# Recurrent token mixer with gated convolution, followed by a convolutional feed-forward block

A Trainium2 kernel in Tile, and a series of changes to it. Each change is traced through the code, then its result is given.

`mixer` handles 1024 tokens as two halves for the projections and four quarters for the recurrence, with four chunks of 64 tokens in each quarter. `elementwise` builds scaled keys and queries in `l8` tiles, `scores`, `inverses`, `keys` and `merge` prepare each quarter's triangular systems, and `chunk` carries the state through `w.R` and accumulates outputs in the PSUM tile `Y`. TensorE does the projections with weights and activations split into high and low parts, while VectorE, ScalarE and GpSimd do the elementwise work. A second phase runs `ffn_up`, `norm_ffn` and `ffn_down`. Every tile in SBUF or PSUM takes a slot of its tag at its first write, in code order, and tracked reads and writes order the engines.

## The inputs

The reference program's inputs, by name, type and shape:

~~~text
x: float32 [1, 1024, 1024]
w_in_first: float32 [1024, 2720]
mu_first: float32 [1696]
w_in_rest: float32 [0, 1024, 2752]
mu_rest: float32 [0, 1728]
vres_v0: float32 [0, 512]
vres_up: float32 [0, 32, 512]
decay_w0: float32 [1, 512]
decay_up: float32 [1, 32, 512]
iclr_a0: float32 [1, 512]
iclr_up: float32 [1, 32, 512]
gate_up: float32 [1, 96, 512]
k_k: float32 [1, 512]
k_a: float32 [1, 512]
r_k: float32 [1, 8, 64]
lnx_g: float32 [1, 512]
lnx_b: float32 [1, 512]
cconv_w: float32 [1, 31, 512]
cconv_b: float32 [1, 512]
cln_g: float32 [1, 512]
cln_b: float32 [1, 512]
w_out: float32 [1, 1024, 1024]
norm_pre_mix: float32 [1, 1024]
norm_post_mix: float32 [1, 1024]
norm_pre_ffn: float32 [1, 1024]
norm_post_ffn: float32 [1, 1024]
ffn_up: float32 [1, 1024, 5632]
ffn_conv_w: float32 [1, 3, 5632]
ffn_conv_b: float32 [1, 5632]
ffn_down: float32 [1, 2816, 1024]
~~~

## The kernel

This version passes the check below.

~~~python
import math
from contextlib import ExitStack, contextmanager
from types import SimpleNamespace
import numpy as np
import concourse.bacc as bacc
import concourse.bass as bass
import concourse.mybir as mybir
import concourse.tile as tile
from concourse.bass_utils import run_bass_kernel_spmd
F32 = mybir.dt.float32
F32R = mybir.dt.float32r
BF16 = mybir.dt.bfloat16
AF = mybir.ActivationFunctionType
ALU = mybir.AluOpType
AX = mybir.AxisListType
PSUM = bass.MemoryType.PSUM
DRAM = bass.MemoryType.DRAM
P = 128
SEQ = 1024
D = 1024
KT = D // P
HALF = 512
QUARTER = 256
CH = 64
NCH = QUARTER // CH
NH = 8
D_RWKV = 512
D_CONV = 512
W_LORA = 32
A_LORA = 32
G_LORA = 96
CONV_W = 31
D_FF = 2816
FT = D_FF // P
GLU = 2 * D_CONV
RMS_EPS = 1e-6
LN_EPS = 1e-5
GN_EPS = 64e-5
DECAY = math.exp(-0.5)
POOL_LO = 0
WB = (2, 2, 2)
BUFS = {"rk": 4, "v": 2, "wa": 1, "gd": 1, "pt": 6, "l8": 5, "d": 1, "cb": 5, "r": 3,
        "bvg": 2, "y": 1, "mixr": 1, "co": 6, "c": 4, "cacc": 1, "t2": 2}
PRIO = {"rwkv": 1000, "norm": 200000, "conv": 300000, "proj": 400000}
PARAMS = [
    ("mu_r", 4), ("mu_k", 4), ("mu_v", 4), ("mu_wa", 1), ("mu_g", 1),
    ("k_k", 4), ("k_a", 4), ("r_k", 4), ("lnx_g", 4), ("lnx_b", 4),
    ("w0", 4), ("a0", 4), ("cb", 4), ("cln_g", 4), ("cln_b", 4),
    ("pre_mix", 8), ("pre_ffn", 8), ("cw", 4 * CONV_W),
    ("fw", 3 * 2 * FT), ("fb", 2 * FT),
]
POFF = {}
_o = 0
for _n, _c in PARAMS:
    POFF[_n] = _o
    _o += _c
NPAR = _o
CONSTS = [("ident", 128), ("blk", 128), ("mask", 65), ("scan", 256)]
COFF = {}
_o = 0
for _n, _c in CONSTS:
    COFF[_n] = (_o, _o + _c)
    _o += _c
NCONST = _o
def constants():
    c = np.zeros((P, NCONST), np.float32)
    def put(name, v):
        c[:, COFF[name][0]:COFF[name][1]] = v
    i = np.arange(P)
    put("ident", np.eye(P))
    put("blk", (i[:, None] // 64) == (i[None, :] // 64))
    put("mask", (i[:, None] % CH) <= np.arange(-1, CH)[None, :])
    put("scan", (np.arange(QUARTER) % CH != 0)[None, :])
    return c
class Trunk:
    def __init__(self, ctx, tc, a):
        self.ctx, self.tc, self.nc, self.a = ctx, tc, tc.nc, a
        self.at = dict(PRIO)
        self.n = self.nw = 0
        self.pool_lo = 0
    def nm(self, s):
        self.n += 1
        return f"{s}_{self.n}"
    @contextmanager
    def stream(self, name):
        old, self.tc.cur_priority = self.tc.cur_priority, self.at[name]
        yield
        self.at[name], self.tc.cur_priority = self.tc.cur_priority, old
    def bank(self, tag="pb"):
        return self.psum.tile([P, 512], F32, tag=tag, bufs=self.banks[tag], name=self.nm(tag))
    def tl(self, tag, shape, dt=F32):
        return self.mix.tile(shape, dt, tag=tag, bufs=BUFS[tag], name=self.nm(tag))
    def par(self, name, j, n=P):
        c = POFF[name] + j
        return self.params[:n, c:c + 1]
    def con(self, name):
        return self.const[:, COFF[name][0]:COFF[name][1]]
    def mm(self, out, lhsT, rhs, start=True, stop=True, skip=False):
        return self.nc.tensor.matmul(out, lhsT, rhs, start=start, stop=stop, skip_group_check=skip)
    def after(self, i, first):
        self.tc.add_manual_dep(
            i.ins, first.ins.name,
            mybir.DependencyInfo(mybir.DependencyClass.NoSync, mybir.DependencyReason.DATA),
            reason="the bank's first matmul clears it")
    def transpose(self, out, in_, n=P):
        self.nc.tensor.transpose(out, in_, self.con("ident")[:n, :n])
    def rstd(self, out, ssum, scale, eps, tag="var"):
        n = out.shape[1]
        v = self.small.tile([P, 8], F32, tag=tag, name=self.nm("var"))
        self.nc.vector.tensor_scalar(v[:, :n], ssum, scale, eps, ALU.mult, ALU.add)
        self.nc.gpsimd.tensor_tensor(out, v[:, :n], self.mhalf[:, :n], ALU.pow)
    def split(self, hi, lo, src, pool=False):
        self.nc.scalar.copy(hi, src)
        eng = self.nc.gpsimd if pool else self.nc.vector
        eng.tensor_tensor(lo, src, hi.bitcast(F32), ALU.subtract)
    def weight(self, src, shape):
        with self.tc.high_priority():
            raw = self.wp.tile(shape, F32, tag="wr", bufs=WB[0], name=self.nm("wr"))
            self.nc.sync.dma_start(raw, src)
            hi = self.wp.tile(shape, F32R, tag="wh", bufs=WB[1], name=self.nm("wh"))
            lo = self.wp.tile(shape, F32R, tag="wl", bufs=WB[2], name=self.nm("wl"))
            self.nw += 1
            self.split(hi, lo, raw, self.nw % 4 < self.pool_lo)
        return hi, lo
    def setup(self):
        nc, tc, ctx, a = self.nc, self.tc, self.ctx, self.a
        pool = lambda name, **kw: ctx.enter_context(tc.tile_pool(name=name, bufs=1, **kw))
        self.cp = pool("const")
        self.small = ctx.enter_context(tc.tile_pool(name="small", bufs=6))
        self.wp = ctx.enter_context(tc.tile_pool(name="wp", bufs=1))
        self.hp = ctx.enter_context(tc.tile_pool(name="hp", bufs=2 * KT))
        self.dp = pool("dram", space=DRAM)
        cp = self.cp
        self.params = cp.tile([P, NPAR], F32, name="params")
        nc.sync.dma_start(self.params, a["params"])
        self.const = cp.tile([P, NCONST], F32, name="const")
        nc.sync.dma_start(self.const, a["consts"])
        self.mhalf = cp.tile([P, 8], F32, name="mhalf")
        nc.gpsimd.memset(self.mhalf, -0.5)
        self.mixd = self.dp.tile([SEQ, D], F32, name="mixd")
        self.x1d = self.dp.tile([SEQ, D], F32, name="x1d")
        self.ssq = cp.tile([P, 8, 4], F32, name="ssq")
    def setup_mixer(self, ctx):
        nc, tc, a = self.nc, self.tc, self.a
        pool = lambda name, bufs=1: ctx.enter_context(tc.tile_pool(name=name, bufs=bufs))
        cp = pool("mconst")
        self.mix = pool("mix")
        self.psum = ctx.enter_context(tc.tile_pool(name="psum", bufs=1, space=PSUM))
        self.banks = {"pb": 2, "pn": 1, "pe": 2}
        self.xs = [self.psum.tile([P, 512], F32, name=f"xs{g}") for g in range(2)]
        self.Y = self.psum.tile([P, 512], F32, name="Y")
        self.lora = cp.tile([P, 2, D_RWKV], F32, name="lora")
        nc.sync.dma_start(self.lora, a["lora"])
        n = POFF["k_k"]
        self.omu = cp.tile([P, n], F32, name="omu")
        nc.vector.tensor_scalar(self.omu, self.params[:, :n], -1.0, 1.0, ALU.mult, ALU.add)
        ka = POFF["k_a"]
        self.hw0 = cp.tile([P, 8], F32, name="hw0")
        nc.vector.tensor_scalar(self.hw0, self.params[:, POFF["w0"]:POFF["w0"] + 8], 0.5, None, ALU.mult)
        self.ka = cp.tile([P, 8], F32, name="ka")
        ka = self.params[:, POFF["k_a"]:POFF["k_a"] + 4]
        nc.vector.tensor_scalar(self.ka[:, 0:4], ka, 0.5, None, ALU.mult)
        nc.vector.tensor_scalar(self.ka[:, 4:8], ka, -0.5, 1.0, ALU.mult, ALU.add)
        self.hcw = cp.tile([P, 4 * CONV_W], F32, name="hcw")
        nc.vector.tensor_scalar(self.hcw, self.params[:, POFF["cw"]:POFF["cw"] + 4 * CONV_W], 0.5, None, ALU.mult)
        self.carry = cp.tile([P, n], F32, name="carry")
        self.ccarry = cp.tile([P, 4, CONV_W - 1], F32, name="ccarry")
    def channels(self, rows, gname, hs, toks):
        nc = self.nc
        n = len(rows) * P
        per = 512 // n
        for k0 in range(0, KT, per):
            ps = self.bank("pn")
            for i in range(per):
                k = k0 + i
                for t, row in enumerate(rows):
                    o = (k % 4) * P
                    self.transpose(ps[:, i * n + t * P:i * n + (t + 1) * P], row[k // 4][:, o:o + P])
            for i in range(per):
                g = self.par(gname, k0 + i)
                hi, lo = hs[k0 + i]
                pv = ps[:, i * n:(i + 1) * n]
                nc.scalar.activation(hi[:, toks], pv, AF.Copy, scale=g)
                nc.vector.scalar_tensor_tensor(lo[:, toks], pv, g, hi[:, toks].bitcast(F32), ALU.mult, ALU.subtract)
    def pairs(self, what):
        return [tuple(self.hp.tile([P, HALF], F32R, tag="h", name=self.nm(what)) for _ in range(2))
                for _ in range(KT)]
    def norm_rows(self, h, rows):
        nc = self.nc
        for t, row in enumerate(rows):
            rs = slice(h * HALF + t * P, h * HALF + (t + 1) * P)
            ss = self.small.tile([P, 4], F32, tag="ss", name=self.nm("ss"))
            for j in range(2):
                nc.sync.dma_start(row[j], self.a["x"][rs, j * 512:(j + 1) * 512])
                junk = self.tl("pt", [P, 512])
                nc.scalar.activation(junk, row[j], AF.Square, accum_out=ss[:, j:j + 1])
            nc.vector.tensor_tensor(ss[:, 2:3], ss[:, 0:1], ss[:, 1:2], ALU.add)
            self.rstd(ss[:, 3:4], ss[:, 2:3], 1.0 / D, RMS_EPS)
            for j in range(2):
                nc.scalar.activation(row[j], row[j], AF.Copy, scale=ss[:, 3:4])
    def project(self, src, m, hs):
        ps = self.bank()
        for j in range(2):
            wh, wl = self.weight(src[j], [P, 4, m])
            for kk in range(4):
                hi, lo = hs[4 * j + kk]
                first, last = j == 0 and kk == 0, j == 1 and kk == 3
                self.mm(ps[:m], wh[:, kk], hi, start=first, stop=False)
                self.mm(ps[:m], wh[:, kk], lo, start=False, stop=False)
                self.mm(ps[:m], wl[:, kk], hi, start=False, stop=last)
        return ps
    def shift(self, ps, out, mu, h, n=P):
        nc = self.nc
        m = self.params[:n, mu:mu + 1]
        with self.tc.high_priority():
            nc.scalar.activation(out, ps[:n], AF.Copy, scale=self.omu[:n, mu:mu + 1])
            if h == 1:
                nc.vector.scalar_tensor_tensor(
                    out[:, 0:1], self.carry[:n, mu:mu + 1], m, out[:, 0:1], ALU.mult, ALU.add)
            else:
                nc.vector.tensor_copy(self.carry[:n, mu:mu + 1], ps[:n, HALF - 1:HALF])
            nc.vector.scalar_tensor_tensor(
                out[:, 1:], ps[:n, :HALF - 1], m, out[:, 1:], ALU.mult, ALU.add)
    def wa_in(self, h, hs, st):
        nc = self.nc
        ps = self.project(self.a["w_wa"], 64, hs)
        wa = self.tl("wa", [64, HALF])
        self.shift(ps, wa, POFF["mu_wa"], h, 64)
        nc.scalar.activation(wa[:W_LORA], wa[:W_LORA], AF.Tanh)
        st["wa"] = wa
    def gate_in(self, h, hs, st):
        nc = self.nc
        ps = self.project(self.a["w_g"], G_LORA, hs)
        g = self.tl("gd", [G_LORA, HALF])
        self.shift(ps, g, POFF["mu_g"], h, G_LORA)
        nc.scalar.activation(g, g, AF.Tanh, scale=0.5)
        nc.vector.tensor_scalar(g, g, 0.5, 0.5, ALU.mult, ALU.add)
        st["g"] = g
    def rkv_in(self, h, hs, st, name):
        name, pp = name
        j = "rkv".index(name)
        t = self.tl("v" if name == "v" else "rk", [P, 2, HALF])
        for l in range(2):
            i = 4 * j + 2 * pp + l
            self.shift(self.project(self.a["w_in"][i], P, hs), t[:, l], POFF["mu_r"] + i, h)
        st[name, pp] = t
    def glu_in(self, h, hs, st, i):
        nc, a = self.nc, self.a
        ps2 = self.project(a["w_in"][16 + i], P, hs)
        c = self.tl("c", [P, CONV_W - 1 + HALF])
        with self.tc.high_priority():
            nc.scalar.activation(c[:, CONV_W - 1:], ps2, AF.Tanh, scale=0.5)
        ps1 = self.project(a["w_in"][12 + i], P, hs)
        if h == 0:
            nc.gpsimd.memset(c[:, :CONV_W - 1], 0.0)
        else:
            nc.gpsimd.tensor_copy(c[:, :CONV_W - 1], self.ccarry[:, i])
        with self.tc.high_priority():
            nc.vector.scalar_tensor_tensor(c[:, CONV_W - 1:], c[:, CONV_W - 1:], 1.0, ps1, ALU.add, ALU.mult)
        if h == 0:
            nc.gpsimd.tensor_copy(self.ccarry[:, i], c[:, HALF:])
        st["c", i] = c
    def conv(self, st, i):
        nc = self.nc
        c, co = st["c", i], self.tl("co", [P, HALF])
        st["co", i] = co
        w = lambda j: self.hcw[:, i * CONV_W + j:i * CONV_W + j + 1]
        nc.scalar.activation(co, c[:, :HALF], AF.Identity, scale=w(0), bias=self.par("cb", i))
        for j in range(1, CONV_W):
            nc.vector.scalar_tensor_tensor(co, c[:, j:j + HALF], w(j), co, ALU.mult, ALU.add)
    def conv_norm(self, st):
        nc = self.nc
        co = [st["co", i] for i in range(4)]
        for t in range(4):
            sl = slice(t * P, (t + 1) * P)
            ps = self.bank("pn")
            for i in range(4):
                self.transpose(ps[:, i * P:(i + 1) * P], co[i][:, sl])
            bs = self.small.tile([P, 6], F32, tag="cs", name=self.nm("bs"))
            nc.vector.bn_stats(bs, ps)
            mv = self.small.tile([P, 4], F32, tag="cs", name=self.nm("mv"))
            nc.vector.bn_aggr(mv[:, 0:2], bs)
            self.rstd(mv[:, 2:3], mv[:, 1:2], 1.0, LN_EPS, "cv")
            xn = self.tl("t2", [P, D_CONV])
            nc.vector.tensor_scalar(xn, ps, mv[:, 0:1], mv[:, 2:3], ALU.subtract, ALU.mult)
            ps = self.bank("pn")
            for i in range(4):
                self.transpose(ps[:, i * P:(i + 1) * P], xn[:, i * P:(i + 1) * P])
            for i in range(4):
                nc.scalar.activation(co[i][:, sl], ps[:, i * P:(i + 1) * P], AF.Silu,
                                     bias=self.par("cln_b", i), scale=self.par("cln_g", i))
    def elementwise(self, q, st):
        nc = self.nc
        off = (q % 2) * QUARTER
        tok = slice(off, off + QUARTER)
        w3 = lambda t: t.rearrange("p l (c t) -> p l c t", c=NCH)
        flat = lambda t: t.rearrange("p l t -> p (l t)")
        temp = lambda: self.tl("pt", [P, 2, QUARTER])
        halves = [slice(l * QUARTER, (l + 1) * QUARTER) for l in range(2)]
        w = SimpleNamespace(off=off, st=st, GD=[], bon=[], R=[], CB=[], bv=[])
        w.GE = self.small.tile([P, NCH, NH], F32, tag="GE", bufs=2, name=self.nm("GE"))
        w.AR, w.BK = (self.tl("l8", [P, 4, NCH, 2, CH]) for _ in range(2))
        kks = []
        for pp in range(2):
            k, kk = st["k", pp][:, :, tok], temp()
            ss = self.bank("pe")
            for l in range(2):
                nc.scalar.activation(kk[:, l], k[:, l], AF.Square, scale=self.par("k_k", 2 * pp + l))
            self.mm(ss, self.con("blk"), flat(kk))
            nc.vector.tensor_scalar(flat(kk), ss, 1e-24, None, ALU.max)
            kks.append(kk)
        for kk in kks:
            nc.scalar.activation(kk, kk, AF.Ln)
        for kk in kks:
            nc.scalar.activation(kk, kk, AF.Exp, scale=-0.5)
        for pp in range(2):
            r, k = (st[n, pp][:, :, tok] for n in "rk")
            ar, bk = w.AR[:, 2 * pp:2 * pp + 2], w.BK[:, 2 * pp:2 * pp + 2]
            kk, sg, aa, e = kks[pp], temp(), temp(), temp()
            wf, av = self.bank("pe"), self.bank("pe")
            for l in range(2):
                p = 2 * pp + l
                cs = slice(p * P, (p + 1) * P)
                so = halves[l]
                self.mm(wf[:, so], self.lora[:W_LORA, 0, cs], st["wa"][:W_LORA, tok])
                self.mm(av[:, so], self.lora[W_LORA:64, 0, cs], st["wa"][W_LORA:, tok])
                nc.scalar.activation(sg[:, l], wf[:, so], AF.Tanh, bias=self.hw0[:, p:p + 1], scale=0.5)
                nc.scalar.activation(aa[:, l], av[:, so], AF.Tanh, bias=self.hw0[:, 4 + p:5 + p], scale=0.5)
            nc.vector.tensor_scalar(flat(sg), flat(sg), 1.0, None, ALU.add)
            for l in range(2):
                nc.vector.tensor_tensor_scan(sg[:, l], self.con("scan"), sg[:, l], 0.0, ALU.mult, ALU.add)
                nc.vector.scalar_tensor_tensor(kk[:, l], k[:, l], self.par("k_k", 2 * pp + l), kk[:, l],
                                               ALU.mult, ALU.mult)
            nc.scalar.activation(e, sg, AF.Exp, scale=-0.5 * DECAY)
            nc.scalar.activation(sg, sg, AF.Exp, scale=0.5 * DECAY)
            nc.vector.tensor_tensor(ar[:, :, :, 0, 1:], w3(kk)[:, :, :, 1:], w3(e)[:, :, :, :CH - 1], ALU.mult)
            nc.gpsimd.tensor_copy(ar[:, :, :, 0, 0:1], w3(kk)[:, :, :, 0:1])
            nc.vector.tensor_tensor(ar[:, :, :, 1, :], w3(r), w3(e), ALU.mult)
            gd = self.small.tile([P, 2 * NCH], F32, tag="gd", bufs=4, name=self.nm("gd"))
            last = w3(e)[:, :, :, CH - 1]
            nc.scalar.copy(gd.rearrange("p (l c) -> p l c", l=2), last)
            for hd in range(2):
                nc.scalar.copy(w.GE[64:128, :, 4 * pp + hd:4 * pp + hd + 3:2],
                               last[64 * hd:64 * hd + 64].rearrange("p l c -> p c l"))
            nc.vector.scalar_tensor_tensor(flat(kk), flat(aa), 1.0, flat(kk), ALU.add, ALU.mult)
            nc.vector.scalar_tensor_tensor(bk[:, :, :, 1, :], w3(kk), -0.5, w3(sg), ALU.mult, ALU.mult)
            for l in range(2):
                p = 2 * pp + l
                nc.scalar.activation(aa[:, l], aa[:, l], AF.Identity,
                                     bias=self.ka[:, 4 + p:5 + p], scale=self.ka[:, p:p + 1])
            nc.vector.tensor_tensor(aa, aa, k, ALU.mult)
            nc.vector.tensor_tensor(bk[:, :, :, 0, :], w3(aa), w3(sg), ALU.mult)
            for l in range(2):
                nc.vector.scalar_tensor_tensor(aa[:, l], r[:, l], self.par("r_k", 2 * pp + l), aa[:, l],
                                               ALU.mult, ALU.mult)
            w.GD.append(gd)
            w.bon.append(aa)
        return w
    def scores(self, w, j):
        nc = self.nc
        AR, BK = w.AR, w.BK
        if j == 0:
            w.L = self.tl("l8", [P, NCH * NH, CH])
        Lq = w.L
        mask = lambda o: self.con("mask")[:, o:o + CH].unsqueeze(1).broadcast_to([P, 4, CH])
        for c in (2 * j, 2 * j + 1):
            CB = self.tl("cb", [P, NH, 2, CH])
            w.CB.append(CB)
            for hd in range(2):
                hp = slice(64 * hd, 64 * hd + 64)
                ps = self.bank("pe")
                for p in range(4):
                    self.mm(ps[:, p * P:(p + 1) * P], BK[hp, p, c].rearrange("p a t -> p (a t)"),
                            AR[hp, p, c].rearrange("p a t -> p (a t)"))
                pv = ps.rearrange("p (u a t) -> p u a t", u=4, a=2)
                us = slice(c * NH + hd, (c + 1) * NH, 2)
                nc.vector.tensor_tensor(Lq[:, us], pv[:, :, 0], mask(0), ALU.mult)
                nc.vector.tensor_tensor(CB[:, hd::2, 0], pv[:, :, 1], mask(1), ALU.mult)
    def keys(self, w):
        nc = self.nc
        for pp in range(2):
            bv = w.BK[:, 2 * pp:2 * pp + 2].rearrange("p l c a t -> p (l c) (a t)")
            ge = w.GD[pp].unsqueeze(2).broadcast_to([P, 2 * NCH, 2 * CH])
            nc.vector.tensor_tensor(bv, bv, ge, ALU.mult)
        for c in range(NCH):
            ps = self.bank("pe")
            for p in range(4):
                self.transpose(ps[:, p * P:(p + 1) * P], w.BK[:, p, c].rearrange("p a t -> p (a t)"))
            nc.scalar.copy(w.CB[c][:, :, 1], ps.rearrange("p (h t) -> p h t", h=NH))
    def bonus(self, w):
        nc = self.nc
        st, off = w.st, w.off
        for j in range(2):
            bo = self.bank("pe")
            b = self.tl("bvg", [P, 4, P])
            for pp in range(2):
                self.mm(bo[:, pp * 256:(pp + 1) * 256], self.con("blk"), w.bon[pp][:, :, j * P:(j + 1) * P])
            for pp in range(2):
                nc.vector.tensor_tensor(b[:, 2 * pp:2 * pp + 2],
                                        bo[:, pp * 256:(pp + 1) * 256].rearrange("p (l t) -> p l t", l=2),
                                        st["v", pp][:, :, off + j * P:off + (j + 1) * P], ALU.mult)
            w.bv.append(b)
    def inverses(self, w):
        nc = self.nc
        Lq = w.L
        w.D = Dq = self.tl("d", [P, 32, 32])
        for b in range(2):
            s = slice(64 + 32 * b, 96 + 32 * b)
            w.mark = nc.vector.transpose(Dq[s], Lq[s, :, 32 * b:32 * b + 32].rearrange("p u t -> p t u"))
        dv = Dq[64:128]
        nc.gpsimd.memset(dv.rearrange("p i j -> p (i j)")[:, ::33], 1.0)
        for j in range(1, 31):
            n = 31 - j
            tmp = self.small.tile([P, 256], F32, tag="sub", bufs=1, name=self.nm("sub"))
            tv = tmp[64:128, :n * j].rearrange("p (i c) -> p i c", i=n)
            nc.gpsimd.tensor_tensor(tv, dv[:, j + 1:, j:j + 1].broadcast_to([64, n, j]),
                                    dv[:, j:j + 1, :j].broadcast_to([64, n, j]), ALU.mult)
            nc.gpsimd.tensor_tensor(dv[:, j + 1:, :j], dv[:, j + 1:, :j], tv, ALU.add)
    def merge(self, w):
        nc = self.nc
        Lq, Dq = w.L, w.D
        w.RT = RT = self.tl("l8", [P, NCH * NH, CH])
        nc.gpsimd.memset(RT[32:64, :, 0:32], 0.0)
        for b in range(2):
            s = slice(64 + 32 * b, 96 + 32 * b)
            o = slice(32 * b, 32 * b + 32)
            nc.vector.transpose(RT[o, :, o].rearrange("p u i -> p i u"), Dq[s])
        nc.vector.transpose(RT[64:96, :, 0:32].rearrange("p u j -> p j u"), Dq[64:96].rearrange("p i j -> p j i"))
        for hf in range(2):
            ps = self.bank("pe")
            for u in range(16):
                g = 16 * hf + u
                self.mm(ps[32:64, u * 32:(u + 1) * 32], Lq[64:96, g, 32:64], RT[64:96, g, 0:32])
            nc.scalar.copy(Dq[32:64, 16 * hf:16 * hf + 16], ps[32:64].rearrange("p (u t) -> p u t", u=16))
            ps = self.bank("pe")
            for u in range(16):
                g = 16 * hf + u
                self.mm(ps[0:32, u * 32:(u + 1) * 32], Dq[32:64, g], RT[32:64, g, 32:64])
            nc.scalar.copy(RT[0:32, 16 * hf:16 * hf + 16, 32:64], ps[0:32].rearrange("p (u t) -> p u t", u=16))
        lv = Lq.rearrange("p (c q d) t -> p d q c t", c=NCH, q=4)
        rv = RT.rearrange("p (c q d) t -> p d q c t", c=NCH, q=4)
        for hd in range(2):
            hp = slice(64 * hd, 64 * hd + 64)
            for l in range(2):
                ls = slice(2 * l, 2 * l + 2)
                nc.scalar.copy(lv[64:128, hd, ls], w.AR[hp, ls, :, 0])
                nc.scalar.copy(rv[64:128, hd, ls], w.AR[hp, ls, :, 1])
    def values(self, w, c):
        R = w.R[c]
        ps = self.bank("pe")
        for p in range(4):
            self.transpose(ps[0:64, p * P:(p + 1) * P],
                           w.st["v", p // 2][:, p % 2, w.off + c * CH:w.off + (c + 1) * CH])
        self.nc.scalar.copy(R[0:64], ps[0:64].rearrange("p (h t) -> p h t", h=NH))
    def recurrence(self, w, c, mixr, last):
        nc = self.nc
        Lq, RT, R, CB, Y = w.L, w.RT, w.R[c], w.CB[c], self.Y
        yr = slice(64 * (c % 2), 64 * (c % 2) + 64)
        heads = lambda t: t.rearrange("p (h t) -> p h t", t=CH)
        if not last:
            nxt = self.tl("r", [P, NH, CH])
            if c == NCH - 1:
                self.R = nxt
            else:
                w.R.append(nxt)
        first = None
        for g in range(2):
            hs = range(4 * g, 4 * g + 4)
            gs = slice(4 * g, 4 * g + 4)
            xs = self.xs[g]
            o = lambda h, b=0: slice(b + (h % 4) * CH, b + (h % 4 + 1) * CH)
            for h in hs:
                self.mm(xs[0:64, o(h)], Lq[:, c * NH + h], R[:, h])
            for h in hs:
                i = self.mm(Y[yr, h * CH:(h + 1) * CH], RT[64:128, c * NH + h], R[64:128, h],
                            start=first is None, stop=False, skip=True)
                if first is None:
                    first = i
                else:
                    self.after(i, first)
            XG = self.small.tile([P, 4, CH], F32, tag="XG", bufs=2, name=self.nm("XG"))
            nc.scalar.copy(XG[0:64], heads(xs[0:64, 0:256]))
            if not last:
                nc.gpsimd.tensor_tensor(XG[64:128], R[64:128, gs],
                                        w.GE[64:128, c, gs].unsqueeze(2).broadcast_to([64, 4, CH]), ALU.mult)
            for h in hs:
                self.mm(xs[64:128, o(h)], RT[0:64, c * NH + h], XG[0:64, h % 4])
            nc.scalar.copy(R[64:128, gs], heads(xs[64:128, 0:256]))
            if not last:
                for h in hs:
                    self.mm(xs[64:128, o(h, 256)], CB[:, h, 1], R[:, h])
                nc.vector.tensor_tensor(nxt[64:128, gs], heads(xs[64:128, 256:512]), XG[64:128], ALU.add)
            for h in hs:
                self.mm(Y[yr, h * CH:(h + 1) * CH], CB[:, h, 0], R[:, h], start=False, stop=True, skip=True)
        if c % 2 == 0:
            return
        j = c // 2
        y = self.tl("y", [P, NH, CH])
        nc.scalar.copy(y, heads(Y))
        y2 = self.bank("pe")
        s = self.small.tile([P, 3, NH], F32, tag="gn", name=self.nm("gn"), bufs=3)
        bc = lambda t: t.unsqueeze(2).broadcast_to([P, NH, CH])
        nc.vector.tensor_reduce(s[:, 0], y, AX.X, ALU.add)
        nc.vector.tensor_scalar(s[:, 0], s[:, 0], -1.0 / CH, None, ALU.mult)
        nc.vector.tensor_tensor(y, y, bc(s[:, 0]), ALU.add)
        nc.scalar.activation(heads(y2), y, AF.Square)
        nc.vector.tensor_reduce(s[:, 1], heads(y2), AX.X, ALU.add)
        self.rstd(s[:, 2], s[:, 1], 1.0 / CH, GN_EPS, "gv")
        nc.vector.tensor_tensor(y, y, bc(s[:, 2]), ALU.mult)
        ps, gp = self.bank("pe"), self.bank("pe")
        yv = y.rearrange("p h t -> p (h t)")
        ts = slice(w.off + j * P, w.off + (j + 1) * P)
        for p in range(4):
            o = slice(p * P, (p + 1) * P)
            self.transpose(ps[:, o], yv[:, o])
        for p in range(4):
            o = slice(p * P, (p + 1) * P)
            self.mm(gp[:, o], self.lora[:G_LORA, 1, o], w.st["g"][:, ts])
        ms = mixr[:, :, ts]
        for p in range(4):
            nc.scalar.activation(ms[:, p], ps[:, p * P:(p + 1) * P], AF.Identity,
                                 bias=self.par("lnx_b", p), scale=self.par("lnx_g", p))
        nc.vector.tensor_tensor(ms, ms, w.bv[j], ALU.add)
        nc.vector.tensor_tensor(ms, ms, gp.rearrange("p (a t) -> p a t", a=4), ALU.mult)
    def rows_project(self, acts, src, nk, tags, evac):
        for ch in range(2):
            pss = [self.bank(t) for t in tags]
            for k in range(nk):
                wh, wl = self.weight(src[ch, k], [P, 512])
                hi, lo = acts[k]
                for t in range(4):
                    s = slice(t * P, (t + 1) * P)
                    self.mm(pss[t], hi[:, s], wh, start=k == 0, stop=False)
                    self.mm(pss[t], hi[:, s], wl, start=False, stop=False)
                    self.mm(pss[t], lo[:, s], wh, start=False, stop=k == nk - 1)
            for t in range(4):
                evac(t, ch, pss[t])
    def w_out(self, h, mixr, co):
        nc = self.nc
        if h == 0:
            acts = self.pairs("m")
        else:
            acts = []
            for tags in (("l8", "l8"), ("l8", "l8")):
                two = [self.tl(n, [P, 4, HALF], F32R) for n in tags]
                acts += [tuple(b[:, k] for b in two) for k in range(4)]
        for k in range(KT):
            self.split(*acts[k], mixr[:, k] if k < 4 else co[k - 4])
        def evac(ch, pss):
            for b, ps in enumerate(pss):
                o = self.tl("t2", [P, 512])
                with self.tc.high_priority():
                    nc.vector.tensor_copy(o, ps)
                    for t in range(2):
                        tt = 4 * h + 2 * b + t
                        c = slice(t * 256, (t + 1) * 256)
                        nc.scalar.activation(ps[:, c], ps[:, c], AF.Square, accum_out=self.ssq[:, tt, ch:ch + 1])
                r = h * HALF + b * 256
                nc.sync.dma_start(
                    self.mixd[r:r + 256, ch * 256:(ch + 1) * 256].rearrange("(t p) c -> p t c", t=2),
                    o.rearrange("p (t c) -> p t c", t=2))
        for ch in range(4):
            pss = [self.bank(), self.bank()]
            first = [None, None]
            for k2 in range(KT // 2):
                wh, wl = self.weight(self.a["w_out"][ch, k2], [P, 2, 256])
                for kk in range(2):
                    k = 2 * k2 + kk
                    hi, lo = acts[k]
                    for t in range(4):
                        s = slice(t * P, (t + 1) * P)
                        out = pss[t // 2][:, (t % 2) * 256:(t % 2 + 1) * 256]
                        start = k == 0 and t % 2 == 0
                        i = self.mm(out, hi[:, s], wh[:, kk], start=start, stop=False, skip=True)
                        if start:
                            first = i
                        elif k == 0:
                            self.after(i, first)
                        self.mm(out, hi[:, s], wl[:, kk], start=False, stop=False, skip=True)
                        self.mm(out, lo[:, s], wh[:, kk], start=False, stop=k == KT - 1, skip=True)
            evac(ch, pss)
    def setup_ffn(self, ctx):
        nc, tc = self.nc, self.tc
        pool = lambda name, bufs=1: ctx.enter_context(tc.tile_pool(name=name, bufs=bufs))
        cp = pool("fconst")
        self.psum = ctx.enter_context(tc.tile_pool(name="psum2", bufs=1, space=PSUM))
        self.banks = {"pb": 6, "pn": 2}
        self.rowp = pool("rowp")
        self.ap = pool("actp", 2 * FT)
        self.hbp = pool("hbp", 4)
        self.f2p = pool("f2p", 5)
        self.post_mix, self.post_ffn = (cp.tile([P, D], F32, name=n) for n in ("post_mix", "post_ffn"))
        nc.sync.dma_start(self.post_mix, self.a["post_mix"].broadcast_to([P, D]))
        nc.sync.dma_start(self.post_ffn, self.a["post_ffn"].broadcast_to([P, D]))
        self.fcarry = cp.tile([P, 2 * FT, 2], F32, name="fcarry")
        self.fss = cp.tile([P, 8, 2], F32, name="fss")
    def row(self, tag, n):
        return self.rowp.tile([P, D], F32, tag=tag, bufs=n, name=self.nm(tag))
    def norm_ffn(self, h, row, post):
        nc = self.nc
        hs = self.pairs("f")
        for tp in range(2):
            rows = []
            for t in range(2):
                tt = 4 * h + 2 * tp + t
                rs = slice(tt * P, (tt + 1) * P)
                m, x = row(), row()
                nc.sync.dma_start(m, self.mixd[rs])
                nc.sync.dma_start(x, self.a["x"][rs])
                s = self.small.tile([P, 4], F32, tag="ss", name=self.nm("ss"))
                nc.vector.tensor_reduce(s[:, 0:1], self.ssq[:, tt], AX.X, ALU.add)
                self.rstd(s[:, 1:2], s[:, 0:1], 1.0 / D, RMS_EPS)
                nc.vector.scalar_tensor_tensor(m, m, s[:, 1:2], post, ALU.mult, ALU.mult)
                nc.vector.tensor_tensor(x, x, m, ALU.add)
                nc.sync.dma_start(self.x1d[rs], x)
                nc.scalar.activation(m, x, AF.Square, accum_out=s[:, 2:3])
                self.rstd(s[:, 3:4], s[:, 2:3], 1.0 / D, RMS_EPS)
                nc.scalar.activation(m, x, AF.Copy, scale=s[:, 3:4])
                rows.append((m[:, :512], m[:, 512:]))
            self.channels(rows, "pre_ffn", hs, slice(tp * 256, (tp + 1) * 256))
        return hs
    def ffn_up(self, h, hs):
        nc, a = self.nc, self.a
        acts = []
        for i in range(FT):
            accs = []
            for br in range(2):
                ch = br * FT + i
                ps = self.project(a["ffn_up"][ch], P, hs)
                hb = self.hbp.tile([P, 2 + HALF], F32, tag="hb", name=self.nm("hb"))
                with self.tc.high_priority():
                    nc.scalar.copy(hb[:, 2:], ps)
                if h == 0:
                    nc.gpsimd.memset(hb[:, :2], 0.0)
                    nc.gpsimd.tensor_copy(self.fcarry[:, ch], hb[:, HALF:])
                else:
                    nc.gpsimd.tensor_copy(hb[:, :2], self.fcarry[:, ch])
                acc = self.f2p.tile([P, HALF], F32, tag="f2", name=self.nm("acc"))
                w = lambda j: self.par("fw", j * 2 * FT + ch)
                if br == 0:
                    nc.vector.tensor_scalar(acc, hb[:, :HALF], w(0), self.par("fb", ch), ALU.mult, ALU.add)
                    for j in (1, 2):
                        nc.vector.scalar_tensor_tensor(acc, hb[:, j:j + HALF], w(j), acc, ALU.mult, ALU.add)
                else:
                    tmp = self.f2p.tile([P, HALF], F32, tag="f2", name=self.nm("tmp"))
                    nc.gpsimd.tensor_scalar(acc, hb[:, :HALF], w(0), self.par("fb", ch), ALU.mult, ALU.add)
                    for j in (1, 2):
                        nc.gpsimd.tensor_scalar(tmp, hb[:, j:j + HALF], w(j), None, ALU.mult)
                        nc.gpsimd.tensor_tensor(acc, acc, tmp, ALU.add)
                accs.append(acc)
            nc.scalar.activation(accs[0], accs[0], AF.Gelu_apprx_tanh)
            nc.vector.tensor_tensor(accs[0], accs[0], accs[1], ALU.mult)
            hi = self.ap.tile([P, HALF], F32R, tag="act", name=self.nm("ahi"))
            lo = self.ap.tile([P, HALF], F32R, tag="act", name=self.nm("alo"))
            self.split(hi, lo, accs[0])
            acts.append((hi, lo))
        return acts
    def ffn_down(self, h, acts):
        nc = self.nc
        rows = [None] * 4
        def evac(t, ch, ps):
            tt = 4 * h + t
            rs = slice(tt * P, (tt + 1) * P)
            if ch == 0:
                rows[t] = self.row("row", 5)
            f = rows[t]
            cs = slice(ch * 512, (ch + 1) * 512)
            with self.tc.high_priority():
                nc.vector.tensor_copy(f[:, cs], ps)
                nc.scalar.activation(ps, ps, AF.Square, accum_out=self.fss[:, tt, ch:ch + 1])
            if ch == 0:
                return
            s = self.small.tile([P, 2], F32, tag="ss", name=self.nm("ss"))
            nc.vector.tensor_tensor(s[:, 0:1], self.fss[:, tt, 0:1], self.fss[:, tt, 1:2], ALU.add)
            self.rstd(s[:, 1:2], s[:, 0:1], 1.0 / D, RMS_EPS)
            x = self.row("row", 5)
            nc.sync.dma_start(x, self.x1d[rs])
            nc.vector.scalar_tensor_tensor(f, f, s[:, 1:2], self.post_ffn, ALU.mult, ALU.mult)
            nc.vector.tensor_tensor(x, x, f, ALU.add)
            nc.sync.dma_start(self.a["out"][rs], x)
        self.rows_project(acts, self.a["ffn_down"], FT, ("pb",) * 4, evac)
    def run(self):
        self.setup()
        sts = [{}, {}]
        with ExitStack() as ctx:
            self.setup_mixer(ctx)
            self.pool_lo = POOL_LO
            h0 = self.mixer(sts)
            self.pool_lo = 0
        with ExitStack() as ctx:
            self.setup_ffn(ctx)
            acts = self.ffn_up(0, h0)
            h1 = self.norm_ffn(1, lambda: self.row("nrow", 4), self.post_mix)
            self.ffn_down(0, acts)
            acts = self.ffn_up(1, h1)
            self.ffn_down(1, acts)
    def mixer(self, sts):
        nc = self.nc
        W = [None] * 4
        mixes = [None] * 2
        def project(h, hs, names):
            with self.stream("proj"):
                for n in names.split():
                    if n == "w":
                        self.wa_in(h, hs, sts[h])
                    elif n == "g":
                        self.gate_in(h, hs, sts[h])
                    elif n[0] == "u":
                        self.glu_in(h, hs, sts[h], int(n[1]))
                    else:
                        self.rkv_in(h, hs, sts[h], (n[0], int(n[1])))
        def elementwise(q):
            with self.stream("rwkv"):
                W[q] = self.elementwise(q, sts[q // 2])
        def chunk(q, c):
            with self.stream("rwkv"):
                if c == 0:
                    W[q].R.append(self.R)
                self.values(W[q], c)
                self.recurrence(W[q], c, mixes[q // 2], q == 3 and c == NCH - 1)
        def step(fn, q, *args):
            if q < 4:
                with self.stream("rwkv"):
                    fn(W[q], *args)
        def prepare(q, chain=True):
            if q:
                chunk(q - 1, 0)
            if q < 4:
                elementwise(q)
            if q:
                chunk(q - 1, 1)
            step(self.scores, q, 0)
            if q:
                chunk(q - 1, 2)
            step(self.scores, q, 1)
            step(self.inverses, q)
            step(self.keys, q)
            if q:
                chunk(q - 1, 3)
            step(self.merge, q)
        def conv(h, tiles, q):
            with self.stream("conv"), self.tc.issue_after(W[q].mark.ins):
                for i in tiles:
                    self.conv(sts[h], i)
        def conv_norm(h):
            with self.stream("conv"):
                self.conv_norm(sts[h])
        def channels(rows, hs):
            with self.stream("norm"):
                self.channels(rows, "pre_mix", hs, slice(0, HALF))
        cut = lambda t: (t[:, :512], t[:, 512:])
        with self.stream("norm"):
            two = [self.tl("l8", [P, 2, D]) for _ in range(2)]
            rows = [cut(two[t // 2][:, t % 2]) for t in range(4)]
            self.norm_rows(0, rows)
        hs = self.pairs("h")
        channels(rows, hs)
        self.R = self.tl("r", [P, NH, CH])
        nc.vector.memset(self.R[64:128], 0.0)
        project(0, hs, "k0 k1 w r0 r1")
        with self.stream("norm"):
            two = self.tl("mixr", [P, 2, D])
            rows = [cut(two[:, t]) for t in range(2)]
            rows += [cut(self.tl("cb", [P, D])), tuple(self.tl("co", [P, 512]) for _ in range(2))]
            self.norm_rows(1, rows)
        prepare(0)
        project(0, hs, "v0 v1 g u0 u1")
        conv(0, (0, 1), 0)
        project(0, hs, "u2 u3")
        hs = self.pairs("h")
        channels(rows, hs)
        step(self.bonus, 0)
        mixes[0] = self.tl("mixr", [P, 4, HALF])
        prepare(1)
        conv(0, (2, 3), 1)
        conv_norm(0)
        project(1, hs, "k0 u0 k1 u1 r0 u2 r1 u3 w")
        step(self.bonus, 1)
        prepare(2)
        conv(1, (0, 1), 2)
        project(1, hs, "v0 v1 g")
        step(self.bonus, 2)
        with self.stream("proj"):
            self.w_out(0, mixes[0], [sts[0]["co", i] for i in range(4)])
        mixes[1] = self.tl("mixr", [P, 4, HALF])
        prepare(3)
        conv(1, (2, 3), 3)
        conv_norm(1)
        step(self.bonus, 3)
        with self.stream("norm"):
            post = self.tl("v", [P, D])
            nc.sync.dma_start(post, self.a["post_mix"].broadcast_to([P, D]))
            h0 = self.norm_ffn(0, lambda: self.tl("rk", [P, D]), post)
        prepare(4)
        with self.stream("proj"):
            self.w_out(1, mixes[1], [sts[1]["co", i] for i in range(4)])
        return h0
def pack(ins):
    f = lambda n: np.asarray(ins[n], np.float32)
    out = {}
    out["x"] = f("x").reshape(SEQ, D)
    w = f("w_in_first")
    def kmajor(cols):
        m = cols.shape[1]
        return np.ascontiguousarray(cols.reshape(2, 4, P, m).transpose(0, 2, 1, 3))
    q0 = GLU
    starts = [q0 + i * P for i in range(12)] + [i * P for i in range(8)]
    out["w_in"] = np.stack([kmajor(w[:, s:s + P]) for s in starts])
    o3 = q0 + 3 * D_RWKV
    out["w_wa"] = kmajor(w[:, o3:o3 + W_LORA + A_LORA])
    out["w_g"] = kmajor(w[:, o3 + W_LORA + A_LORA:])
    lora = np.zeros((P, 2, D_RWKV), np.float32)
    lora[:W_LORA, 0] = f("decay_up")[0]
    lora[W_LORA:W_LORA + A_LORA, 0] = f("iclr_up")[0]
    lora[:G_LORA, 1] = f("gate_up")[0]
    out["lora"] = lora
    def rows(m, nk):
        return np.ascontiguousarray(m.reshape(nk, P, 2, 512).transpose(2, 0, 1, 3))
    out["w_out"] = np.ascontiguousarray(
        f("w_out")[0].reshape(KT // 2, 2, P, 4, 256).transpose(3, 0, 2, 1, 4))
    out["ffn_down"] = rows(f("ffn_down")[0], FT)
    up = f("ffn_up")[0]
    out["ffn_up"] = np.ascontiguousarray(up.reshape(2, 4, P, 2 * FT, P).transpose(3, 0, 2, 1, 4))
    mu = f("mu_first")
    def pad(v):
        r = np.zeros(P, np.float32)
        r[:v.size] = v
        return r
    o = 3 * D_RWKV
    vals = {
        "mu_r": mu[:512], "mu_k": mu[512:1024], "mu_v": mu[1024:1536],
        "mu_wa": pad(mu[o:o + 64]), "mu_g": pad(mu[o + 64:]),
        "k_k": f("k_k")[0], "k_a": f("k_a")[0], "r_k": f("r_k")[0].reshape(-1),
        "lnx_g": f("lnx_g")[0], "lnx_b": f("lnx_b")[0], "w0": f("decay_w0")[0], "a0": f("iclr_a0")[0],
        "cb": f("cconv_b")[0], "cln_g": f("cln_g")[0], "cln_b": f("cln_b")[0],
        "pre_mix": f("norm_pre_mix")[0], "pre_ffn": f("norm_pre_ffn")[0],
        "cw": f("cconv_w")[0].reshape(CONV_W, 4, P).transpose(1, 0, 2).reshape(-1),
        "fw": f("ffn_conv_w")[0].reshape(-1), "fb": f("ffn_conv_b")[0],
    }
    out["params"] = np.ascontiguousarray(
        np.concatenate([vals[n].reshape(c, P) for n, c in PARAMS]).T)
    out["consts"] = constants()
    out["post_mix"] = f("norm_post_mix")
    out["post_ffn"] = f("norm_post_ffn")
    return out
def build(nc, arrays):
    a = {n: nc.dram_tensor(n, v.shape, F32, kind="ExternalInput").ap() for n, v in arrays.items()}
    a["out"] = nc.dram_tensor("out", (SEQ, D), F32, kind="ExternalOutput").ap()
    with tile.TileContext(nc, schedule_with_timeline_sim=True) as tc, ExitStack() as ctx:
        Trunk(ctx, tc, a).run()
def kernel(**inputs):
    arrays = pack(inputs)
    nc = bacc.Bacc("TRN2", target_bir_lowering=False, num_devices=1)
    build(nc, arrays)
    res = run_bass_kernel_spmd(nc, [arrays], core_ids=[0])
    return np.asarray(res.results[0]["out"]).reshape(np.shape(inputs["x"]))
~~~

## The check

Each version is built for the chip and then run in the instruction-level simulator with its race detector on. The run must end, and the outputs must be finite and agree with the reference within bounds. A version can fail by a data race (a PSUM bank conflict among them), a semaphore race, a deadlock, NaN or inf, wrong values, a read of memory that it has not written, or a refusal by the build. The simulator fills memory that was never written with NaN and refuses most reads of bytes that still belong to an earlier tile. Tile gives a tile its slot at its first write; tiles of one tag take their slots in the order in which the code first writes them, while other ready work may be reordered; a deadlock over slots is found when the kernel is built.

## Change 1, to the kernel above

This one passes the check and is taken as given; some later changes start from it.

~~~diff
--- before.py
+++ after.py
@@ -38,8 +38,8 @@
 GN_EPS = 64e-5
 DECAY = math.exp(-0.5)
 POOL_LO = 0
-WB = (2, 2, 2)
-BUFS = {"rk": 4, "v": 2, "wa": 1, "gd": 1, "pt": 6, "l8": 5, "d": 1, "cb": 5, "r": 3,
+WB = (1, 1, 1)
+BUFS = {"rk": 4, "v": 2, "wa": 1, "gd": 1, "pt": 7, "l8": 5, "d": 1, "cb": 6, "r": 3,
         "bvg": 2, "y": 1, "mixr": 1, "co": 6, "c": 4, "cacc": 1, "t2": 2}
 PRIO = {"rwkv": 1000, "norm": 200000, "conv": 300000, "proj": 400000}
 PARAMS = [
@@ -126,7 +126,7 @@
         nc, tc, ctx, a = self.nc, self.tc, self.ctx, self.a
         pool = lambda name, **kw: ctx.enter_context(tc.tile_pool(name=name, bufs=1, **kw))
         self.cp = pool("const")
-        self.small = ctx.enter_context(tc.tile_pool(name="small", bufs=6))
+        self.small = ctx.enter_context(tc.tile_pool(name="small", bufs=4))
         self.wp = ctx.enter_context(tc.tile_pool(name="wp", bufs=1))
         self.hp = ctx.enter_context(tc.tile_pool(name="hp", bufs=2 * KT))
         self.dp = pool("dram", space=DRAM)
@@ -161,8 +161,8 @@
         ka = self.params[:, POFF["k_a"]:POFF["k_a"] + 4]
         nc.vector.tensor_scalar(self.ka[:, 0:4], ka, 0.5, None, ALU.mult)
         nc.vector.tensor_scalar(self.ka[:, 4:8], ka, -0.5, 1.0, ALU.mult, ALU.add)
-        self.hcw = cp.tile([P, 4 * CONV_W], F32, name="hcw")
-        nc.vector.tensor_scalar(self.hcw, self.params[:, POFF["cw"]:POFF["cw"] + 4 * CONV_W], 0.5, None, ALU.mult)
+        cw = self.params[:, POFF["cw"]:POFF["cw"] + 4 * CONV_W]
+        nc.vector.tensor_scalar(cw, cw, 0.5, None, ALU.mult)
         self.carry = cp.tile([P, n], F32, name="carry")
         self.ccarry = cp.tile([P, 4, CONV_W - 1], F32, name="ccarry")
     def channels(self, rows, gname, hs, toks):
@@ -264,7 +264,7 @@
         nc = self.nc
         c, co = st["c", i], self.tl("co", [P, HALF])
         st["co", i] = co
-        w = lambda j: self.hcw[:, i * CONV_W + j:i * CONV_W + j + 1]
+        w = lambda j: self.par("cw", i * CONV_W + j)
         nc.scalar.activation(co, c[:, :HALF], AF.Identity, scale=w(0), bias=self.par("cb", i))
         for j in range(1, CONV_W):
             nc.vector.scalar_tensor_tensor(co, c[:, j:j + HALF], w(j), co, ALU.mult, ALU.add)
@@ -722,22 +722,18 @@
             if q < 4:
                 with self.stream("rwkv"):
                     fn(W[q], *args)
-        def prepare(q, chain=True):
+        def prepare(q):
             if q:
                 chunk(q - 1, 0)
-            if q < 4:
-                elementwise(q)
+            step(self.scores, q, 0)
             if q:
                 chunk(q - 1, 1)
-            step(self.scores, q, 0)
-            if q:
-                chunk(q - 1, 2)
             step(self.scores, q, 1)
             step(self.inverses, q)
             step(self.keys, q)
             if q:
+                chunk(q - 1, 2)
                 chunk(q - 1, 3)
-            step(self.merge, q)
         def conv(h, tiles, q):
             with self.stream("conv"), self.tc.issue_after(W[q].mark.ins):
                 for i in tiles:
@@ -763,6 +759,7 @@
             rows = [cut(two[:, t]) for t in range(2)]
             rows += [cut(self.tl("cb", [P, D])), tuple(self.tl("co", [P, 512]) for _ in range(2))]
             self.norm_rows(1, rows)
+        elementwise(0)
         prepare(0)
         project(0, hs, "v0 v1 g u0 u1")
         conv(0, (0, 1), 0)
@@ -770,14 +767,20 @@
         hs = self.pairs("h")
         channels(rows, hs)
         step(self.bonus, 0)
+        step(self.merge, 0)
+        elementwise(1)
         mixes[0] = self.tl("mixr", [P, 4, HALF])
         prepare(1)
         conv(0, (2, 3), 1)
         conv_norm(0)
-        project(1, hs, "k0 u0 k1 u1 r0 u2 r1 u3 w")
         step(self.bonus, 1)
+        step(self.merge, 1)
+        project(1, hs, "k0 k1 w u0 r0 u1 r1 u2 u3")
+        elementwise(2)
         prepare(2)
         conv(1, (0, 1), 2)
+        elementwise(3)
+        step(self.merge, 2)
         project(1, hs, "v0 v1 g")
         step(self.bonus, 2)
         with self.stream("proj"):
@@ -787,6 +790,7 @@
         conv(1, (2, 3), 3)
         conv_norm(1)
         step(self.bonus, 3)
+        step(self.merge, 3)
         with self.stream("norm"):
             post = self.tl("v", [P, D])
             nc.sync.dma_start(post, self.a["post_mix"].broadcast_to([P, D]))
~~~

## Change 2, on top of change 1

~~~diff
--- before.py
+++ after.py
@@ -38,8 +38,8 @@
 GN_EPS = 64e-5
 DECAY = math.exp(-0.5)
 POOL_LO = 0
-WB = (1, 1, 1)
-BUFS = {"rk": 4, "v": 2, "wa": 1, "gd": 1, "pt": 7, "l8": 5, "d": 1, "cb": 6, "r": 3,
+WB = (2, 2, 2)
+BUFS = {"rk": 4, "v": 2, "wa": 1, "gd": 1, "pt": 6, "l8": 5, "d": 1, "cb": 5, "r": 3,
         "bvg": 2, "y": 1, "mixr": 1, "co": 6, "c": 4, "cacc": 1, "t2": 2}
 PRIO = {"rwkv": 1000, "norm": 200000, "conv": 300000, "proj": 400000}
 PARAMS = [
~~~

The change sets `WB` back to two slots per weight tag, `pt` to six and `cb` to five, and leaves the reordered `mixer` as it is. Two things are to be checked: whether six `pt` slots suffice for `elementwise(3)` while quarter 2's `bon` tiles await `bonus`, and whether five `cb` slots suffice for `scores(q, 1)` placed before `chunk(q - 1, 2)`.

At `elementwise(3)`, quarter 2's two `bon` tiles, two `kk`, one `sg` and one `aa` fill the six `pt` slots before `e` is written. `bonus(2)` could free two, but its `pe` banks come in code order after the second `wf` and `av`, whose readers need later `pt` tiles. That is a circle, yet it lies in code after `prepare(1)`, where another closes first.

In `prepare(1)`, `scores(1, 1)` follows `chunk(0, 1)`. `CB[2]` and `CB[3]` of quarter 0 are still unread by their chunks, and quarter 1 holds its first three: five of five `cb` slots. At `c` = 3 the fourth `CB` of quarter 1 waits, while its score products sit in both `pe` banks until they are masked into it.

A `cb` slot comes free only when `chunk(0, 2)` has read quarter 0's `CB[2]`. Those matmuls need `R[0:64]` from `values`, which needs a `pe` bank behind those of `keys(1)`. `keys(1)` cannot get its first bank because both are held for the waiting `CB`. The circle is closed.

Verdict: it deadlocks.

Result: the version deadlocked.

~~~text
DeadlockException: Deadlock detected!
Tile l8_458_2401 (needed by I-2402, InstMemset from kernel.py::423) is waiting for a slot of tag 'l8' of pool 'mix' (bufs=5); all of that tag's slots are held by l8_151_741, l8_327_1591, l8_333_1677, l8_334_1678, l8_356_1823.
Tile cb_376_1955 (needed by I-1962, InstTensorTensor from kernel.py::378) is waiting for a slot of tag 'cb' of pool 'mix' (bufs=5); all of that tag's slots are held by cb_158_772, cb_161_787, cb_357_1824, cb_360_1839, cb_373_1940.
Tile pe_410_2066 (needed by I-2067, InstMatmult from kernel.py::106) is waiting for a slot of tag 'pe' of pool 'psum' (bufs=2); all of that tag's slots are held by pe_377_1956, pe_378_1963.
[cut]
~~~

## Change 3, to the kernel above

~~~diff
--- before.py
+++ after.py
@@ -126,7 +126,7 @@
         nc, tc, ctx, a = self.nc, self.tc, self.ctx, self.a
         pool = lambda name, **kw: ctx.enter_context(tc.tile_pool(name=name, bufs=1, **kw))
         self.cp = pool("const")
-        self.small = ctx.enter_context(tc.tile_pool(name="small", bufs=6))
+        self.small = ctx.enter_context(tc.tile_pool(name="small", bufs=4))
         self.wp = ctx.enter_context(tc.tile_pool(name="wp", bufs=1))
         self.hp = ctx.enter_context(tc.tile_pool(name="hp", bufs=2 * KT))
         self.dp = pool("dram", space=DRAM)
~~~

The change lowers the default number of slots per tag in the `small` pool from six to four. Two things are to be checked: whether four `cs` slots cover the `bs` and `mv` tiles that `conv_norm` has live at once, and whether four `ss` slots cover the statistics held in `norm_rows`, `norm_ffn` and `ffn_down` without a circular wait.

In `conv_norm` each `t` writes one `bs` and one `mv` under tag `cs`. `bs` is last read by `nc.vector.bn_aggr(mv[:, 0:2], bs)`, and `mv` by the `tensor_scalar` that fills `xn`. One `t` therefore needs two slots at its peak, and neither tile waits for a `cs` tile of a later `t`. Four slots hold two such pairs.

Under `ss`, `norm_rows` takes one tile per row and drops it once the row is scaled. `norm_ffn` takes one per row and last reads it in `nc.scalar.activation(m, x, AF.Copy, scale=s[:, 3:4])`, before `channels`. `ffn_down` takes one per token tile, last read when `f` is scaled. No row needs a second `ss` tile to finish its first. `norm_ffn(1, ...)` may wait for `hp` slots held by `ffn_up(0, h0)`, but `ffn_up` uses no `ss` tile, so no circle forms.

The other default tags, `var`, `cv` and `gv`, hold one `v` each from its write to the `ALU.pow` that reads it. `GE`, `gd`, `sub`, `XG` and `gn` state their own `bufs`.

Verdict: it passes the check.

Result: the version passed the check.

## Change 4, on top of change 3

~~~diff
--- before.py
+++ after.py
@@ -38,8 +38,8 @@
 GN_EPS = 64e-5
 DECAY = math.exp(-0.5)
 POOL_LO = 0
-WB = (2, 2, 2)
-BUFS = {"rk": 4, "v": 2, "wa": 1, "gd": 1, "pt": 6, "l8": 5, "d": 1, "cb": 5, "r": 3,
+WB = (1, 1, 1)
+BUFS = {"rk": 4, "v": 2, "wa": 1, "gd": 1, "pt": 7, "l8": 5, "d": 1, "cb": 6, "r": 3,
         "bvg": 2, "y": 1, "mixr": 1, "co": 6, "c": 4, "cacc": 1, "t2": 2}
 PRIO = {"rwkv": 1000, "norm": 200000, "conv": 300000, "proj": 400000}
 PARAMS = [
@@ -264,7 +264,7 @@
         nc = self.nc
         c, co = st["c", i], self.tl("co", [P, HALF])
         st["co", i] = co
-        w = lambda j: self.hcw[:, i * CONV_W + j:i * CONV_W + j + 1]
+        w = lambda j: self.par("cw", i * CONV_W + j)
         nc.scalar.activation(co, c[:, :HALF], AF.Identity, scale=w(0), bias=self.par("cb", i))
         for j in range(1, CONV_W):
             nc.vector.scalar_tensor_tensor(co, c[:, j:j + HALF], w(j), co, ALU.mult, ALU.add)
~~~

The change cuts `WB` to one slot per weight tag, raises `pt` to seven and `cb` to six, and makes `conv` read its taps from `params` through `par("cw", ...)`. Two things are to be checked: whether single `wr`, `wh` and `wl` slots are always released for the next `weight` call, and whether `conv` taps carry the scale that the output of `glu_in` requires.

`weight` writes `raw`, then `hi`, then `lo`. `raw` is free after the subtraction in `split`, and `hi` and `lo` are free after the matmuls of that `weight` call. In `project`, `rows_project` and `w_out` those matmuls stand before the next `weight` call and use activations written earlier and banks that earlier work releases. With one slot per tag, the next call waits for work that never needs it. The larger `pt` and `cb` only add slots.

`glu_in` writes `AF.Tanh` of half its input into `c` and then forms (`c` + 1) times `ps1`. As a sigmoid is (1 + tanh(x/2))/2, `c` is twice the gated value. `hcw` still holds the taps times 0.5, but `conv` no longer reads it: `self.par("cw", i * CONV_W + j)` returns the unscaled column of `params`.

With a the correct tap sum and b the bias `cb`, `co` becomes 2a + b in place of a + b. The normalisation in `conv_norm` would cancel a factor common to both terms, up to `LN_EPS`, but b is not doubled. Every token's four convolution tiles reach `w_out` with wrong values.

Verdict: it gives wrong values.

Result: the version gave wrong values.

~~~text
output 0 (1, 1024, 1024): relative error 2.818e-02 (under 2e-2 is asked for); farthest at (0, 0, 149): -0.6446813941001892 for -1.3999907970428467
~~~

## Change 5, on top of change 1

~~~diff
--- before.py
+++ after.py
@@ -722,12 +722,16 @@
             if q < 4:
                 with self.stream("rwkv"):
                     fn(W[q], *args)
-        def prepare(q):
+        def prepare(q, chain=True):
             if q:
                 chunk(q - 1, 0)
+            if q < 4:
+                elementwise(q)
+            if q:
+                chunk(q - 1, 1)
             step(self.scores, q, 0)
             if q:
-                chunk(q - 1, 1)
+                chunk(q - 1, 2)
             step(self.scores, q, 1)
             step(self.inverses, q)
             step(self.keys, q)
~~~

The change adds calls to `elementwise(q)` and `chunk(q - 1, 2)` inside `prepare` and moves `chunk(q - 1, 1)` ahead of the first `scores` step. Two things are to be checked: whether each chunk updates `w.R` and `Y` exactly as the recurrence requires over the whole of `prepare`, and whether the `l8` and `pt` slots suffice for all `elementwise` calls in `mixer`.

After `step(self.keys, q)` the lines `chunk(q - 1, 2)` and `chunk(q - 1, 3)` still stand, so the chunks run 0, 1, 2, 2, 3. In the first pass over chunk 2, `R` is `w.R[2]`, with the state in rows 64 to 127. `nc.scalar.copy(R[64:128, gs], heads(xs[64:128, 0:256]))` replaces that state with solved vectors, and `w.R.append(nxt)` stores the next state as `w.R[3]`.

In the second pass `values` rewrites only `R[0:64]`, so the matmuls take the solved vectors for the state. `Y` has not been copied out, because an even `c` returns early. The pass opens with `start=first is None`; the Trainium skill's PSUM page states that such a matmul clears the written bits of its bank in the quadrants it writes. Rows 0 to 63 of `Y` are overwritten with wrong sums.

Chunk 3 reads the sound `w.R[3]`, and `w.R[4]` has no reader, so the damage to the recurrence output is chunk 2 of each quarter, tokens 640 to 703 among them. Slots hold: replaced `AR`, `BK` and `bon` tiles have no reader after their call and come free, and `pt` peaks at seven.

Verdict: it gives wrong values.

Result: the version gave wrong values.

~~~text
output 0 (1, 1024, 1024): relative error 2.164e-01 (under 2e-2 is asked for); farthest at (0, 641, 834): 6.517653942108154 for 1.6177074909210205
~~~
